# A change to a kernel

A Trainium2 kernel in Tile for eight cores. Each change is traced through the code before it is run; then its result is given, and at the end why.

## The inputs

From the reference program:

~~~python
D_MODEL = 1024
BATCH = 1
SEQ = 128
DEPTH = 2
DEC_BATCH = 1
DEC_SEQ = 256
PAST_LEN = 128
GRID_W = 64
HEAD_DIM = 64
D_ATT = D_MODEL // 2
D_CMLP = D_MODEL // 4
D_CONV = D_MODEL - D_ATT - D_CMLP
D_MIX = D_ATT + D_CMLP + D_CONV
H_ATT = D_ATT // HEAD_DIM
H_CMLP = D_CMLP // HEAD_DIM
CHUNK = 128
CONV_W = 3
NA_KH = 8
NA_KW = 16
NA_QB = 16
NA_KB = 32
D_IN = 3 * D_ATT + 2 * D_CMLP + 3 * D_CONV
D_FF = 2816
N_EXPERTS = 8
TOP_K = 2
N_MOD = 6
EPS = 1e-6
NEG_INF = -1e30
N_DENSE = (DEPTH + 1) // 2
N_MOE = DEPTH // 2
kernel_name = "hybrid_natten_gmlp_shortconv_dit_step"
_drawn_inputs = setup_float32
def setup_float32(seed: int = 0) -> dict:
    key = jax.random.key(0)
    ks = jax.random.split(key, 24)
    nrm = lambda k, shape, s: jax.random.normal(k, shape, jnp.float32) * s
    cache_shape = (DEC_BATCH, DEPTH, PAST_LEN, H_ATT, HEAD_DIM)
    return {
        'x_prompt': nrm(ks[0], (BATCH, SEQ, D_MODEL), 1.0),
        'x_sample': nrm(ks[1], (DEC_BATCH, DEC_SEQ, D_MODEL), 1.0),
        'cache_k': nrm(ks[2], cache_shape, 1.0),
        'cache_v': nrm(ks[3], cache_shape, 1.0),
        'c': nrm(ks[4], (DEC_BATCH, D_MODEL), 1.0),
        'c_ctx': nrm(ks[5], (D_MODEL,), 1.0),
        'w_ada': nrm(ks[6], (DEPTH, D_MODEL, N_MOD * D_MODEL), 0.5 * D_MODEL ** -0.5),
        'b_ada': nrm(ks[7], (DEPTH, N_MOD * D_MODEL), 0.01),
        'norm_g': 1.0 + nrm(ks[8], (DEPTH, 4, D_MODEL), 0.01),
        'w_in': nrm(ks[9], (DEPTH, D_MODEL, D_IN), D_MODEL ** -0.5),
        'w_out': nrm(ks[10], (DEPTH, D_MIX, D_MODEL), D_MIX ** -0.5),
        'rpb': nrm(ks[11], (DEPTH, H_ATT, 2 * NA_KH - 1, 2 * NA_KW - 1), 0.1),
        'g_v': 1.0 + nrm(ks[12], (DEPTH, D_CMLP), 0.01),
        'w_s': nrm(ks[13], (DEPTH, H_CMLP, CHUNK, CHUNK), CHUNK ** -0.5),
        'b_s': 1.0 + nrm(ks[14], (DEPTH, H_CMLP, CHUNK), 0.01),
        'w_conv': nrm(ks[15], (DEPTH, D_CONV, CONV_W), CONV_W ** -0.5),
        'w_ffn_gu': nrm(ks[16], (N_DENSE, D_MODEL, 2 * D_FF), D_MODEL ** -0.5),
        'w_ffn_d': nrm(ks[17], (N_DENSE, D_FF, D_MODEL), D_FF ** -0.5),
        'w_router': nrm(ks[18], (N_MOE, D_MODEL, N_EXPERTS), D_MODEL ** -0.5),
        'w_moe_gu': nrm(ks[19], (N_MOE, N_EXPERTS, D_MODEL, 2 * D_FF), D_MODEL ** -0.5),
        'w_moe_d': nrm(ks[20], (N_MOE, N_EXPERTS, D_FF, D_MODEL), D_FF ** -0.5),
    }
def setup_float32(seed=0):
    import zlib
    import numpy as np
    out = dict(_drawn_inputs(seed))
    spreads = {}
    factors = {'rpb': 200.0,
     'g_v': 141.561,
     'b_s': 200.0,
     'cache_k': 8.0,
     'cache_v': 5.527,
     'norm_g': 2.875}
    for name, (base, spread) in spreads.items():
        noise = np.random.default_rng([zlib.crc32(name.encode()), seed]).standard_normal(out[name].shape)
        drawn = base * np.exp(spread * noise) if base else spread * noise
        out[name] = __import__('jax').numpy.asarray(drawn.astype(out[name].dtype))
    for name, factor in factors.items():
        out[name] = (out[name] * factor).astype(out[name].dtype)
    return out
def setup_inputs():
    return {k: jnp.asarray(v).astype(jnp.bfloat16) for k, v in setup_float32(0).items()}
~~~

## The kernel

This version passes the check below. Parts that the changes do not touch are left out, as marked.

~~~python
import numpy as np
import ml_dtypes
import concourse.bass as bass
from concourse import mybir
BF = mybir.dt.bfloat16
F32 = mybir.dt.float32
I32 = mybir.dt.int32
ALU = mybir.AluOpType
AF = mybir.ActivationFunctionType
AX = mybir.AxisListType
GROUPS = [list(range(8))]
ALL = ("core_a", "core_b", "hbm")
PAIR = ("core_a", "core_b")
EPS = 1e-6
def input_shard_spec():
    return {
        "cache_k": (None, None, None, ALL, None),
        "cache_v": (None, None, None, ALL, None),
        "c": (None, ALL),
        "c_ctx": (ALL,),
        "w_ada": (None, ALL, None),
        "rpb": (None, ALL, None, None),
        "g_v": (None, ALL),
        "w_s": (None, PAIR, None, None),
        "b_s": (None, PAIR, None),
        "w_conv": (None, ALL, None),
        "w_ffn_d": (None, ALL, None),
        "w_moe_gu": (None, ALL, None, None),
        "w_moe_d": (None, ALL, None, None),
    }
def _window_mask():
    c = np.arange(64)
    start = np.clip(c - 8, 0, 48)
    valid = (c[None, :] >= start[:, None]) & (c[None, :] < start[:, None] + 16)
    m = np.where(valid, 0.0, -1e30).astype(np.float32)
    return np.tile(m, (2, 4)).astype(ml_dtypes.bfloat16)
def kernel(tc, ins, outs):
    nc = tc.nc
    V, S, G, T, SP = nc.vector, nc.scalar, nc.gpsimd, nc.tensor, nc.sync
    W = 384
    ident_d = nc.inline_tensor(np.eye(128).astype(ml_dtypes.bfloat16))
    mask_d = nc.inline_tensor(_window_mask())
    tri_d = nc.inline_tensor(np.triu(np.ones((48, 48)), 1).astype(ml_dtypes.bfloat16))
    eye8_d = nc.inline_tensor(np.eye(8).astype(np.float32))
    iota_d = nc.inline_tensor(np.tile(np.arange(1, W + 1), (48, 1)).astype(np.float16))
    scr = [nc.dram_tensor(f"toep{l}", [64, 7, 128], BF) for l in range(2)]
    pid = SP.partition_id()
    with (
        tc.sbuf_pool(name="keep", bufs=1) as keep,
        tc.sbuf_pool(name="ring", bufs=18) as ring,
        tc.sbuf_pool(name="tmp", bufs=2) as tmp,
        tc.psum_pool(name="ps", bufs=8) as psp,
    ):
        def ps(shape, dt=F32):
            n = int(np.prod(shape[1:]))
            full = psp.tile([128, 512 if dt == F32 else 1024], dt, name="ps", tag="ps")
            v = full[: shape[0], :n]
            if len(shape) == 3:
                v = v.rearrange("p (a b) -> p a b", a=shape[1])
            elif len(shape) == 4:
                v = v.rearrange("p (a b c) -> p a b c", a=shape[1], b=shape[2])
            return v
        def kt(shape, dt, name, tag=None):
            return keep.tile(shape, dt, name=name, tag=tag or name)
        hall = kt([128, 8, 8, 48], BF, "hall")
        rows = kt([48, 8, 1040], BF, "rows")
        frecv = kt([128, 8, 384], BF, "frecv")
        orecv = kt([128, 8, 48], BF, "orecv")
        m0r = kt([128, 8, 32], F32, "m0r")
        m1r = kt([128, 8, 64], F32, "m1r")
        m2r = kt([128, 8, 96], F32, "m2r")
        ssr = [kt([128, 8, 3], F32, f"ssr{l}") for l in range(2)]
        kvr = [kt([128, 8, 128], BF, f"kvr{l}") for l in range(2)]
        shared = [hall, rows, frecv, orecv, m0r, m1r, m2r, *ssr, *kvr]
        craw = kt([128, 2], BF, "craw")
        S.dma_start(out=craw[:, 0:1], in_=ins["c_ctx"][:].rearrange("(p o) -> p o", o=1))
        S.dma_start(out=craw[:, 1:2], in_=ins["c"][0, :].rearrange("(p o) -> p o", o=1))
        wada = {}
        def load_ada(l, j):
            t = ring.tile([128, 2048], BF, name="w", tag="w")
            SP.dma_start(out=t[:], in_=ins["w_ada"][l, :, j * 2048:(j + 1) * 2048])
            wada[l, j] = t
        load_ada(0, 0)
        ident = kt([128, 128], BF, "ident")
        S.dma_start(out=ident[:], in_=ident_d[:, :])
        stg1 = kt([96, 128], BF, "stg1", tag="stg1")
        S.dma_start(out=stg1[:], in_=ins["b_ada"][:, :].rearrange("l (n p) -> (l n) p", p=128))
        stg2 = kt([64, 128], BF, "stg2")
        S.dma_start(out=stg2[:], in_=ins["norm_g"][:, :, :].rearrange("l f (n p) -> (l f n) p", p=128))
        xr = kt([128, 3, 1024], BF, "xr", tag="b0")
        SP.dma_start(out=xr[:, 0, :], in_=ins["x_prompt"][0])
        SP.dma_start(out=xr[:, 1:3, :], in_=ins["x_sample"][0].rearrange("(t p) d -> p t d", p=128))
        xo = kt([48, 1024], BF, "xo", tag="rsend")
        def load_win(l):
            t = tmp.tile([128, 8, 352], BF, name="win", tag="win", bufs=1)
            w = ins["w_in"]
            offs = [(0, 64, 0), (512, 64, 64), (1536, 32, 128), (2048, 32, 160), (2304, 32, 192),
                    (2560, 32, 224), (1024, 64, 256), (1792, 32, 320)]
            for src, n, dst in offs:
                SP.dma_start(out=t[:, :, dst:dst + n],
                             in_=w[l, :, bass.ds(pid * n + src, n)].rearrange("(k p) c -> p k c", p=128))
            return t
        def load_wout(l):
            ts = []
            w = ins["w_out"]
            for j in range(4):
                t = ring.tile([128, 2, 1024], BF, name="w", tag="w")
                SP.dma_start(out=t[0:64], in_=w[l, 128 * j:128 * j + 128, :].rearrange("(r p) n -> p r n", p=64))
                SP.dma_start(out=t[64:96], in_=w[l, 512 + 64 * j:512 + 64 * j + 64, :].rearrange("(r p) n -> p r n", p=32))
                SP.dma_start(out=t[96:128], in_=w[l, 768 + 64 * j:768 + 64 * j + 64, :].rearrange("(r p) n -> p r n", p=32))
                ts.append(t)
            return ts
        wsr = kt([128, 2, 128], BF, "wsr")
        ckr = kt([128, 2, 64], BF, "ckr")
# ... lines 115 to 120 left out
        wcv = kt([32, 2, 3], BF, "wcv")
        mask = kt([128, 256], BF, "mask")
        toep2 = kt([128, 2, 2, 256], BF, "toep2")
        toep = [[toep2[:, l, t, :] for t in range(2)] for l in range(2)]
        pad = kt([64, 2, 7, 128], BF, "pad", tag="fs")
        G.memset(pad[:], 0.0)
        tri = kt([48, 48], BF, "tri")
        iot = kt([48, W], mybir.dt.float16, "iot")
        sel8 = kt([48, 8], F32, "sel8")
        wrr = kt([128, 8, 8], BF, "wrr")
        def load_toep_src():
            for l in range(2):
                SP.dma_start(out=pad[:, l, :, 48:79],
                             in_=ins["rpb"][l, 0:1, 4:11, :].broadcast_to([64, 7, 31]))
            for l in range(2):
                SP.dma_start(out=scr[l][:, :, :], in_=pad[:, l])
        def load_params():
            SP.dma_start(out=wsr[:], in_=ins["w_s"][:, 0].rearrange("l p q -> p l q"))
            SP.dma_start(out=ckr[:], in_=ins["cache_k"][0, :, :, 0, :].rearrange("l t d -> t l d"))
            SP.dma_start(out=cv2[:], in_=ins["cache_v"][0, :, :, 0, :].rearrange("l t d -> t l d"))
            SP.dma_start(out=gvb2[:], in_=ins["g_v"][:, :].unsqueeze(0).broadcast_to([128, 2, 32]))
            SP.dma_start(out=bsr2[:], in_=ins["b_s"][:, 0, :].unsqueeze(0))
            SP.dma_start(out=wcv[:], in_=ins["w_conv"][:, :, :].rearrange("l c j -> c l j"))
            SP.dma_start(out=mask[:], in_=mask_d[:, :])
        def load_toep(l):
            for h in range(2):
                for t in range(2):
                    src = bass.AP(scr[l], (3 - 2 * t - h) * 128 + 63, [[7 * 128 - 1, 64], [128, 4], [1, 64]])
                    SP.dma_start(out=toep2[h * 64:h * 64 + 64, l, t, :].rearrange("p (a b) -> p a b", a=4), in_=src)
        def load_moe_params():
            SP.dma_start(out=tri[:], in_=tri_d[:, :])
            SP.dma_start(out=iot[:], in_=iota_d[:, :])
            SP.dma_start(out=sel8[:], in_=eye8_d[bass.ds(pid, 1), :].broadcast_to([48, 8]))
            SP.dma_start(out=wrr[:], in_=ins["w_router"][0].rearrange("(k p) e -> p k e", p=128))
        ones = kt([128, 128], BF, "ones")
        V.memset(ones[:], 1.0)
        onem = kt([128, 1], BF, "onem")
        V.memset(onem[:], 1.0 / 1024)
        ones_f = kt([48, 128], F32, "ones_f")
# ... lines 160 to 165 left out
        load_toep(0)
        SP.dma_start(out=xo[0:16, :], in_=ins["x_prompt"][0, bass.ds(pid * 16, 16), :])
        SP.dma_start(out=xo[16:48, :], in_=ins["x_sample"][0, bass.ds(pid * 32, 32), :])
        load_ada(0, 1)
        load_ada(0, 2)
        wo0 = load_wout(0)
        wgu = []
        for j in range(4):
            t = ring.tile([128, 2, 704], BF, name="w", tag="w")
            for h in range(2):
                SP.dma_start(out=t[:, :, h * 352:h * 352 + 352],
                             in_=ins["w_ffn_gu"][0, 256 * j:256 * j + 256, bass.ds(pid * 352 + h * 2816, 352)].rearrange("(k p) c -> p k c", p=128))
            wgu.append(t)
        wfd = []
        t = ring.tile([128, 2, 1024], BF, name="w", tag="w")
        SP.dma_start(out=t[:], in_=ins["w_ffn_d"][0, 0:256, :].rearrange("(k p) n -> p k n", p=128))
        wfd.append(t)
        t = ring.tile([128, 2, 1024], BF, name="w", tag="w")
        SP.dma_start(out=t[0:96, 0, :], in_=ins["w_ffn_d"][0, 256:352, :])
        wfd.append(t)
        for j in range(3):
            load_ada(1, j)
        load_toep(1)
        load_moe_params()
        win1 = load_win(1)
        wo1 = load_wout(1)
        with tc.collective(replica_groups=GROUPS, shared_outs=[b[:] for b in shared], sems=16) as cc:
            semi = iter(range(16))
            def send(dst, src, pat, kind="repeat"):
                sem = cc.sems[next(semi)]
                inc = cc.remote_dma_broadcast_einops(dst, src, remote_sem=sem, **{kind: pat})
                cc.wait_inc(sem, inc, acquire=[dst])
            csil = kt([128, 2], F32, "csil")
            S.activation(csil[:], craw[:], AF.Silu)
            chl = kt([128, 4], BF, "chl")
            V.tensor_copy(chl[:, 0:2], csil[:])
            V.tensor_tensor(chl[:, 2:4], csil[:], chl[:, 0:2], ALU.subtract)
            bT = kt([128, 96], F32, "bT")
            p = ps([128, 96], BF)
            T.transpose(p, stg1[:], ident[0:96, 0:96])
            V.tensor_copy(bT[:], p)
            gT = kt([128, 2, 4, 8], F32, "gT")
            p = ps([128, 64], BF)
            T.transpose(p, stg2[:], ident[0:64, 0:64])
            V.tensor_copy(gT[:].rearrange("p a b c -> p (a b c)"), p)
            mod = [kt([128, 6, 8, 2], F32, f"mod{l}") for l in range(2)]
            def ada_part(l, j, msend, off):
                p = ps([128, 16, 4])
                w = wada[l, j]
                for n in range(16):
                    T.matmul(p[:, n, :], lhsT=w[:, n * 128:(n + 1) * 128], rhs=chl[:], start=True, stop=True)
                V.tensor_reduce(msend[:, off:off + 32].rearrange("p (n s) -> p n s", s=2),
                                p.rearrange("p n (h s) -> p n s h", h=2), AX.X, ALU.add)
            def ada_sum(l, i0, i1, recv):
                n = (i1 - i0) * 16
                mv = mod[l][:, i0:i1].rearrange("p i d s -> p (i d s)")
                V.tensor_reduce(mv, recv[:].rearrange("p r f -> p f r"), AX.X, ALU.add)
                bv = bT[:, l * 48 + i0 * 8:l * 48 + i1 * 8]
                V.tensor_tensor(mod[l][:, i0:i1].rearrange("p i d s -> p (i d) s"),
                                mod[l][:, i0:i1].rearrange("p i d s -> p (i d) s"),
                                bv.unsqueeze(2).broadcast_to([128, n // 2, 2]), ALU.add)
            m0s = kt([128, 32], F32, "m0s")
            ada_part(0, 0, m0s, 0)
            send(m0r[:], m0s[:], "R p f -> S p R f")
            ss = kt([128, 3], F32, "ss")
            xn = kt([128, 3, 1024], BF, "xn", tag="b1")
            for t in range(2):
                S.activation(xn[:, t, :], xr[:, t, :], AF.Square, accum_out=ss[:, t:t + 1])
            V.scalar_tensor_tensor(xn[:, 2, :], xr[:, 2, :], 1.0, xr[:, 2, :], ALU.mult, ALU.mult, accum_out=ss[:, 2:3])
            rx = kt([128, 3], F32, "rx")
            def rsqrt_mean(out, in_, scale, n):
                t = tmp.tile([128, 3], F32, name="rsm", tag="rsm")
                V.tensor_scalar(t[:in_.shape[0], :n], in_, scale, EPS, ALU.mult, ALU.add)
                G.tensor_tensor(out, t[:in_.shape[0], :n], mhalf[:in_.shape[0], :n], ALU.pow)
            rsqrt_mean(rx[:], ss[:], 1.0 / 1024, 3)
            for t in range(3):
                V.tensor_scalar(xn[:, t, :], xr[:, t, :], rx[:, t:t + 1], None, ALU.mult)
            pxn = [ps([128, 2, 384], BF) for _ in range(4)]
            for k in range(8):
                for t in range(3):
                    T.transpose(pxn[k // 2][:, k % 2, t * 128:(t + 1) * 128], xn[:, t, k * 128:(k + 1) * 128], ident[:])
            xT = kt([128, 8, 48], F32, "xT")
            ada_sum(0, 0, 2, m0r)
# ... lines 249 to 252 left out
            def gb(l, f):
                return gT[:, l, f, :].unsqueeze(2).broadcast_to([128, 8, 2])
            V.scalar_tensor_tensor(Am[0][:], mod[0][:, 1], 1.0, gb(0, 0), ALU.add, ALU.mult)
            hT0 = kt([128, 8, 384], BF, "hT0", tag="b2")
            for k in range(8):
                p = pxn[k // 2][:, k % 2, :]
                S.activation(hT0[:, k, 0:128], p[:, 0:128], AF.Identity,
                             scale=Am[0][:, k, 0:1], bias=mod[0][:, 0, k, 0:1])
                V.tensor_scalar(hT0[:, k, 128:384], p[:, 128:384],
                                Am[0][:, k, 1:2], mod[0][:, 0, k, 1:2], ALU.mult, ALU.add)
            wsT = [kt([128, 128], BF, f"wsT{l}") for l in range(2)]
            kcT = [kt([64, 128], BF, f"kcT{l}") for l in range(2)]
# ... lines 265 to 267 left out
            wrf = kt([128, 8, 8], F32, "wrf")
            V.tensor_copy(identf[:], ident[0:48, 0:48])
            def param_transforms():
                V.tensor_copy(wcf[:], wcv[:])
# ... lines 272 to 284 left out
            def mix_params(l):
                V.scalar_tensor_tensor(Af[l][:], mod[l][:, 4], 1.0, gb(l, 2), ALU.add, ALU.mult)
                V.tensor_tensor(Gm[l][:], mod[l][:, 2], gb(l, 1), ALU.mult)
                V.tensor_tensor(Gf[l][:], mod[l][:, 5], gb(l, 3), ALU.mult)
            def late_mods():
                m1s = kt([128, 64], F32, "m1s")
                for j in range(2):
                    ada_part(0, j + 1, m1s, 32 * j)
                send(m1r[:], m1s[:], "R p f -> S p R f")
                ada_sum(0, 2, 6, m1r)
                mix_params(0)
            def late_mods1():
                m2s = kt([128, 96], F32, "m2s")
                for j in range(3):
                    ada_part(1, j, m2s, 32 * j)
                send(m2r[:], m2s[:], "R p f -> S p R f")
                ada_sum(1, 0, 6, m2r)
                V.scalar_tensor_tensor(Am[1][:], mod[1][:, 1], 1.0, gb(1, 0), ALU.add, ALU.mult)
                mix_params(1)
            def split(fn):
                for s, a, b in ((0, 0, 16), (1, 16, 48)):
                    fn(s, slice(a, b))
            def mulvec(out, in_, vec):
                split(lambda s, c: V.tensor_tensor(out[:, :, c], in_[:, :, c], vec[:, :, s:s + 1].broadcast_to([128, 8, c.stop - c.start]), ALU.mult))
            def own_rms(src):
                sq = tmp.tile([128, 8, 48], BF, name="sq", tag="sq", bufs=1)
# ... lines 311 to 314 left out
                r = tmp.tile([48, 1], F32, name="rr", tag="rr")
                rsqrt_mean(r[:], pc, 1.0, 1)
                dg = tmp.tile([48, 48], F32, name="dgr", tag="dgr")
# ... lines 318 to 321 left out
            def rb(r):
                return r.unsqueeze(1).broadcast_to([128, 8, 48])
            def residual(y, Gvec):
                r = own_rms(y)
                yg = tmp.tile([128, 8, 48], F32, name="e0", tag="e0")
                mulvec(yg, y, Gvec)
                V.tensor_tensor(yg[:], yg[:], rb(r), ALU.mult)
                V.tensor_tensor(xT[:], xT[:], yg[:], ALU.add)
            def prenorm(Avec, shvec, out):
                r = own_rms(xT[:])
                xa = tmp.tile([128, 8, 48], F32, name="e0", tag="e0")
                mulvec(xa, xT, Avec)
                V.tensor_tensor(xa[:], xa[:], rb(r), ALU.mult)
                split(lambda s, c: V.tensor_tensor(out[:, :, c], xa[:, :, c], shvec[:, :, s:s + 1].broadcast_to([128, 8, c.stop - c.start]), ALU.add))
            def mixer(l, h, win, wo, mid):
                def proj(c0, m):
                    p = ps([m, 384])
                    for s, o, n in ((0, 0, 128), (1, 128, 256)):
                        for k in range(8):
                            T.matmul(p[:, o:o + n], lhsT=win[:, k, c0:c0 + m], rhs=h(k, s), start=k == 0, stop=k == 7)
                    return p
                pV = proj(256, 96)
                vmT = tmp.tile([32, 384], F32, name="vmT", tag="vmT", bufs=1)
                S.copy(vmT[:], pV[64:96])
                vT = tmp.tile([64, 384], BF, name="vT", tag="vT", bufs=1)
# ... lines 347 to 350 left out
                gvm = tmp.tile([128, 3, 32], F32, name="gvm", tag="gvm")
                S.activation(gvm[:], pG, AF.Gelu_apprx_tanh)
                pB = proj(128, 128)
                uG = tmp.tile([32, 384], F32, name="uG", tag="uG", bufs=1)
                S.activation(uG[:], pB[0:32], AF.Gelu_apprx_tanh)
                sqv = tmp.tile([128, 3, 32], F32, name="sqv", tag="sqv")
# ... lines 357 to 361 left out
                qT = tmp.tile([64, 384], BF, name="qT", tag="qT", bufs=1)
                S.mul(qT[:], pA[0:64], 0.125)
                kT = tmp.tile([64, 384], BF, name="kT", tag="kT", bufs=1)
# ... lines 365 to 370 left out
                vr = tmp.tile([128, 3, 64], BF, name="vr", tag="vr", bufs=1)
                V.tensor_copy(vr[:], pR)
                cgs = tmp.tile([32, 384], F32, name="cgs", tag="cgs", bufs=1)
                S.copy(cgs[:], pB[64:96])
                bgs = tmp.tile([32, 384], F32, name="bgs", tag="bgs", bufs=1)
                S.copy(bgs[:], pB[32:64])
                zp = tmp.tile([32, 388], BF, name="zp", tag="zp", bufs=1)
# ... lines 378 to 385 left out
                oT = tmp.tile([128, 8, 48], BF, name="oT", tag="oT", bufs=1)
                def blk(ap, off, n):
                    return ap[:, off:off + n].rearrange("p (r t) -> p r t", r=8)
                for a, b, off, n, o in nat:
# ... lines 390 to 410 left out
                for i, (pS, nk, vals, off) in enumerate(jobs):
                    nm = tmp.tile([128, 1], F32, name="nm", tag=f"nm{i}")
                    V.tensor_reduce(nm[:], pS, AX.X, ALU.max, negate=True)
                    P.append(tmp.tile([128, nk * 128], BF, name="P", tag=f"P{i}", bufs=1))
                    sm.append(tmp.tile([128, 1], F32, name="sm", tag=f"sm{i}"))
                    S.activation(P[i][:], pS, AF.Exp, bias=nm[:], accum_out=sm[i][:])
                st = tmp.tile([128, 3], F32, name="st", tag="st")
                V.tensor_reduce(st[:], ssr[l][:].rearrange("p r f -> p f r"), AX.X, ALU.add)
                rv = tmp.tile([128, 3], F32, name="rv", tag="rv")
                rsqrt_mean(rv[:], st[:], 1.0 / 256, 3)
                pPs = []
                for i, (pS, nk, vals, off) in enumerate(jobs):
                    rs = tmp.tile([128, 1], F32, name="rs", tag=f"rs{i}")
                    V.reciprocal(rs[:], sm[i][:])
                    dg = tmp.tile([128, 128], BF, name="dg", tag=f"dg{i}", bufs=1)
# ... lines 426 to 430 left out
                for i, (pS, nk, vals, off) in enumerate(jobs):
                    PT = tmp.tile([128, nk, 128], BF, name="PT", tag=f"PT{i}", bufs=1)
# ... lines 433 to 435 left out
                vmf = tmp.tile([128, 3, 32], F32, name="vmf", tag="vmf")
                V.tensor_tensor(vmf[:], gvm[:], rv[:].unsqueeze(2).broadcast_to([128, 3, 32]), ALU.mult)
                V.tensor_tensor(vmf[:], vmf[:], gvb[l].unsqueeze(1).broadcast_to([128, 3, 32]), ALU.mult)
                vmh = tmp.tile([128, 3, 32], BF, name="vmh", tag="vmh")
                V.tensor_copy(vmh[:], vmf[:])
                vml = tmp.tile([128, 3, 32], BF, name="vml", tag="vml")
# ... lines 442 to 451 left out
                S.copy(oT[0:64, :, 16:48], pO[:, 128:384].rearrange("p (r t) -> p r t", r=8))
                send(orecv[:], oT[:], "R p S f -> S p R f", "rearrange")
                pY2 = ps([128, 8, 48])
                for n in range(8):
                    for r in range(8):
                        T.matmul(pY2[:, n, :], lhsT=wo[r // 2][:, r % 2, n * 128:(n + 1) * 128], rhs=orecv[:, r, :], start=r == 0, stop=r == 7)
                send(kvr[l][:], kvs[:], "R p f -> S p R f")
                SP.dma_start(out=outs[2][0, l].rearrange("t h d -> t h d"), in_=kvr[l][:, :, 0:64])
                SP.dma_start(out=outs[3][0, l].rearrange("t h d -> t h d"), in_=kvr[l][:, :, 64:128])
                residual(pY2, Gm[l])
            def reduce_f():
                pF = ps([128, 384])
                for r in range(8):
                    T.matmul(pF, lhsT=ident[:], rhs=frecv[:, r, :], start=r == 0, stop=r == 7)
                return pF.rearrange("p (k t) -> p k t", k=8)
            mixer(0, lambda k, s: hT0[:, k, 128:384] if s else hT0[:, k, 0:128], win0, wo0, late_mods)
            hs = kt([128, 8, 48], BF, "hs0")
            prenorm(Af[0], mod[0][:, 3], hs)
            send(hall[:], hs[:], "R p k t -> S p R k t")
            late_mods1()
            aT = tmp.tile([128, 3, 384], BF, name="aTf", tag="aTf", bufs=1)
            for f in range(3):
                m = 128 if f < 2 else 96
                pg = ps([128, 8, 48])
                pu = ps([128, 8, 48])
                for k in range(8):
                    T.matmul(pg[:m], lhsT=wgu[k // 2][:, k % 2, f * 128:f * 128 + m], rhs=hall[:, :, k, :], start=k == 0, stop=k == 7)
                for k in range(8):
                    T.matmul(pu[:m], lhsT=wgu[k // 2][:, k % 2, 352 + f * 128:352 + f * 128 + m], rhs=hall[:, :, k, :], start=k == 0, stop=k == 7)
                g = tmp.tile([128, 384], F32, name="g", tag="g")
                S.activation(g[:m], pg[:m].rearrange("p a b -> p (a b)"), AF.Silu)
                V.tensor_tensor(aT[:m, f, :], g[:m], pu[:m].rearrange("p a b -> p (a b)"), ALU.mult)
            fs = kt([128, 8, 8, 48], BF, "fs")
            for n in range(8):
                p = ps([128, 8, 48])
                for f in range(3):
                    m = 128 if f < 2 else 96
                    T.matmul(p, lhsT=wfd[f // 2][:m, f % 2, n * 128:(n + 1) * 128], rhs=aT[:m, f, :], start=f == 0, stop=f == 2)
                (V.tensor_copy if n % 2 else S.copy)(fs[:, :, n, :], p)
            send(frecv[:].rearrange("p r (k t) -> p r k t", k=8), fs[:], "R p S k t -> S p R k t", "rearrange")
            residual(reduce_f(), Gf[0])
            hs1 = kt([128, 8, 48], BF, "hs1")
            prenorm(Am[1], mod[1][:, 0], hs1)
            send(hall[:], hs1[:], "R p k t -> S p R k t")
            mixer(1, lambda k, s: hall[:, :, k, 16:48] if s else hall[:, :, k, 0:16], win1, wo1, lambda: None)
            V.tensor_copy(wrf[:], wrr[:])
            hf = kt([128, 8, 48], F32, "hf")
            prenorm(Af[1], mod[1][:, 3], hf)
            hb = kt([128, 8, 48], BF, "hb")
            S.copy(hb[:], hf[:])
            pL = ps([48, 8])
            for k in range(8):
                T.matmul(pL, lhsT=hf[:, k, :], rhs=wrf[:, k, :], start=k == 0, stop=k == 7)
            rsend = kt([48, 1040], BF, "rsend", tag="rsend")
            p = ps([48, 1024], BF)
            for k in range(8):
                T.transpose(p[:, k * 128:(k + 1) * 128], hb[:, k, :], ident[:])
            V.tensor_copy(rsend[:, 0:1024], p)
            lg = tmp.tile([48, 8], F32, name="lg", tag="lg")
            V.tensor_copy(lg[:], pL)
            top = tmp.tile([48, 8], F32, name="top", tag="top")
            V.max(top[:], lg[:])
            nm1 = tmp.tile([48, 1], F32, name="nm1", tag="nm1")
            V.tensor_scalar(nm1[:], top[:, 0:1], -1.0, None, ALU.mult)
            ex = tmp.tile([48, 8], F32, name="ex", tag="ex")
            S.activation(ex[:], lg[:], AF.Exp, bias=nm1[:])
            sel = tmp.tile([48, 8], F32, name="sel", tag="sel")
            den = tmp.tile([48, 1], F32, name="den", tag="den")
            V.tensor_scalar(sel[:], lg[:], top[:, 1:2], None, ALU.is_ge)
            V.tensor_tensor(sel[:], sel[:], ex[:], ALU.mult)
            V.tensor_reduce(den[:], sel[:], AX.X, ALU.add)
            V.reciprocal(den[:], den[:])
            V.tensor_scalar(sel[:], sel[:], den[:], None, ALU.mult)
            V.tensor_copy(rsend[:, 1024:1032], sel[:])
            V.tensor_tensor(rsend[:, 1032:1040], sel[:], rsend[:, 1024:1032], ALU.subtract)
            send(rows[:], rsend[:], "R p f -> S p R f")
            gsel = kt([48, 8, 8], F32, "gsel")
            V.tensor_tensor(gsel[:], rows[:, :, 1024:1032], rows[:, :, 1032:1040], ALU.add)
            V.tensor_tensor(gsel[:], gsel[:], sel8[:].unsqueeze(1).broadcast_to([48, 8, 8]), ALU.mult)
            ge = kt([48, 8], F32, "ge")
            V.tensor_reduce(ge[:], gsel[:], AX.X, ALU.add)
            m01 = kt([48, 8], BF, "m01")
            V.tensor_scalar(m01[:], ge[:], 0.0, None, ALU.is_gt)
            mc = kt([48, 9], BF, "mc")
            zero8 = kt([48, 8], BF, "zero8")
            V.memset(zero8[:], 0.0)
            V.memset(mc[:, 0:1], 0.0)
            V.tensor_tensor_scan(mc[:, 1:9], m01[:], zero8[:], 0.0, ALU.add, ALU.add)
            pP = ps([48, 8])
            T.matmul(pP, lhsT=tri[:], rhs=m01[:], start=True, stop=False)
            T.matmul(pP, lhsT=ones[0:48, 0:48], rhs=mc[:, 0:8], start=False, stop=True)
            q1 = kt([48, 8], F32, "q1")
            V.scalar_tensor_tensor(q1[:], pP, 1.0, m01[:], ALU.add, ALU.mult)
            oneh = kt([48, 8, W], BF, "oneh", tag="b1")
            for r in range(8):
                V.tensor_scalar(oneh[:, r, :], iot[:], q1[:, r:r + 1], None, ALU.is_equal)
            he = kt([128, 8, W], BF, "he", tag="b0")
            for k in range(8):
                p = ps([128, W])
                for r in range(8):
                    T.matmul(p, lhsT=rows[:, r, k * 128:(k + 1) * 128], rhs=oneh[:, r, :], start=r == 0, stop=r == 7)
                (V.tensor_copy if k % 2 else S.copy)(he[:, k, :], p)
            am = kt([128, 22, W], BF, "am")
            for j in range(11):
                wg = ring.tile([128, 8, 256], BF, name="w", tag="w")
                SP.dma_start(out=wg[:], in_=ins["w_moe_gu"][0, 0, :, j * 256:(j + 1) * 256].rearrange("(k p) c -> p k c", p=128))
                wu = ring.tile([128, 8, 256], BF, name="w", tag="w")
                SP.dma_start(out=wu[:], in_=ins["w_moe_gu"][0, 0, :, 2816 + j * 256:2816 + (j + 1) * 256].rearrange("(k p) c -> p k c", p=128))
                for h2 in range(2):
                    pg = ps([128, W])
                    pu = ps([128, W])
                    for k in range(8):
                        T.matmul(pg, lhsT=wg[:, k, h2 * 128:(h2 + 1) * 128], rhs=he[:, k, :], start=k == 0, stop=k == 7)
                    for k in range(8):
                        T.matmul(pu, lhsT=wu[:, k, h2 * 128:(h2 + 1) * 128], rhs=he[:, k, :], start=k == 0, stop=k == 7)
                    g = tmp.tile([128, 384], F32, name="g", tag="g")
                    S.activation(g[:], pg, AF.Silu)
                    V.tensor_tensor(am[:, 2 * j + h2, :], g[:], pu, ALU.mult)
            gb16 = kt([48, 8], BF, "gb16")
            V.tensor_copy(gb16[:], ge[:])
            gb16l = kt([48, 8], BF, "gb16l")
            V.tensor_tensor(gb16l[:], ge[:], gb16[:], ALU.subtract)
            pg = ps([128, 3])
            for c in range(3):
                for r in range(8):
                    T.matmul(pg[:, c:c + 1], lhsT=oneh[:, r, c * 128:(c + 1) * 128], rhs=gb16[:, r:r + 1], start=r == 0, stop=False)
                    T.matmul(pg[:, c:c + 1], lhsT=oneh[:, r, c * 128:(c + 1) * 128], rhs=gb16l[:, r:r + 1], start=False, stop=r == 7)
            gsl = kt([128, 3], F32, "gsl")
            V.tensor_copy(gsl[:], pg)
            ohT = kt([128, 3, 384], BF, "ohT")
            for c in range(3):
                p = ps([128, 384], BF)
                for r in range(8):
                    T.transpose(p[:, r * 48:(r + 1) * 48], oneh[:, r, c * 128:(c + 1) * 128], ident[0:48, 0:48])
                V.tensor_copy(ohT[:, c, :], p)
            wmd = []
            for j in range(11):
                t = ring.tile([128, 2, 1024], BF, name="w", tag="w")
                SP.dma_start(out=t[:], in_=ins["w_moe_d"][0, 0, j * 256:(j + 1) * 256, :].rearrange("(k p) n -> p k n", p=128))
                wmd.append(t)
            pD = [[ps([128, 512]) for n in range(2)] for c in range(3)]
            for f in range(22):
                for c in range(3):
                    for n in range(2):
                        T.matmul(pD[c][n], lhsT=am[:, f, c * 128:(c + 1) * 128], rhs=wmd[f // 2][:, f % 2, n * 512:(n + 1) * 512], start=f == 0, stop=f == 21)
            fr = kt([128, 3, 1024], BF, "fr", tag="b2")
            for c in range(3):
                S.activation(fr[:, c, 0:512], pD[c][0], AF.Copy, scale=gsl[:, c:c + 1])
                V.tensor_scalar(fr[:, c, 512:1024], pD[c][1], gsl[:, c:c + 1], None, ALU.mult)
            for n in range(8):
                p = ps([128, 8, 48])
                for c in range(3):
                    T.matmul(p, lhsT=fr[:, c, n * 128:(n + 1) * 128], rhs=ohT[:, c, :], start=c == 0, stop=c == 2)
                (V.tensor_copy if n % 2 else S.copy)(fs[:, :, n, :], p)
            send(frecv[:].rearrange("p r (k t) -> p r k t", k=8), fs[:], "R p S k t -> S p R k t", "rearrange")
            residual(reduce_f(), Gf[1])
            xb = kt([128, 8, 48], BF, "xb")
            V.tensor_copy(xb[:], xT[:])
            p = ps([48, 1024], BF)
            for k in range(8):
                T.transpose(p[:, k * 128:(k + 1) * 128], xb[:, k, :], ident[:])
            osend = kt([48, 1024], BF, "osend", tag="rsend")
            S.copy(osend[:], p)
            send(rows[:, :, 0:1024], osend[:], "R p f -> S p R f")
            SP.dma_start(out=outs[0][0].rearrange("(r t) d -> t r d", t=16), in_=rows[0:16, :, 0:1024])
            S.dma_start(out=outs[1][0].rearrange("(r t) d -> t r d", t=32), in_=rows[16:48, :, 0:1024])
~~~

## The check

Each version is built for the chip and then run in the instruction-level simulator with its race detector on. The run must end, and the outputs must be finite and agree with the reference within bounds. A version can fail by a data race, a semaphore race, a deadlock, NaN or inf, wrong values, a read of memory that it has not written, or a refusal by the build. The simulator fills memory that was never written with NaN and refuses most reads of bytes that still belong to an earlier tile. Tile gives a tile its slot at its first write; tiles of one tag take their slots in the order in which the code first writes them, while other ready work may be reordered; a deadlock over slots is found when the kernel is built. The race detector takes semaphore waits and drains, with what follows from them, as order. Queue order serves between TensorE's matmuls and transposes, except in the row-tile case below; on another engine it does not order a compute instruction's write after an earlier compute instruction's read, whatever the distance. It also counts as data races, when nothing orders them, two engines on one PSUM bank and 32-partition quadrant, reads included; two matmuls from different row tiles of one tiling mode into one bank and quadrant; and two Pool instructions in which different Q7 cores both read or both write the same 16 partitions, the cores being counted from each operand's start partition. A wait on an engine's compute instruction covers its earlier compute instructions. Most reads of SBUF or PSUM bytes last written under another tensor's name are refused, padding included.

## Change 1, to the kernel above

~~~diff
--- before.py
+++ after.py
@@ -40,9 +40,9 @@
     W = 384
     ident_d = nc.inline_tensor(np.eye(128).astype(ml_dtypes.bfloat16))
     mask_d = nc.inline_tensor(_window_mask())
-    tri_d = nc.inline_tensor(np.triu(np.ones((48, 48)), 1).astype(ml_dtypes.bfloat16))
+    tri_d = nc.inline_tensor(np.triu(np.ones((128, 128)), 1).astype(ml_dtypes.bfloat16))
     eye8_d = nc.inline_tensor(np.eye(8).astype(np.float32))
-    iota_d = nc.inline_tensor(np.tile(np.arange(1, W + 1), (48, 1)).astype(np.float16))
+    iota_d = nc.inline_tensor(np.tile(np.arange(1, W + 1), (128, 1)).astype(np.float16))
     scr = [nc.dram_tensor(f"toep{l}", [64, 7, 128], BF) for l in range(2)]
     pid = SP.partition_id()
     with (
@@ -63,7 +63,7 @@
         def kt(shape, dt, name, tag=None):
             return keep.tile(shape, dt, name=name, tag=tag or name)
         hall = kt([128, 8, 8, 48], BF, "hall")
-        rows = kt([48, 8, 1040], BF, "rows")
+        rows = kt([128, 3, 1040], BF, "rows")
         frecv = kt([128, 8, 384], BF, "frecv")
         orecv = kt([128, 8, 48], BF, "orecv")
         m0r = kt([128, 8, 32], F32, "m0r")
@@ -124,9 +124,9 @@
         toep = [[toep2[:, l, t, :] for t in range(2)] for l in range(2)]
         pad = kt([64, 2, 7, 128], BF, "pad", tag="fs")
         G.memset(pad[:], 0.0)
-        tri = kt([48, 48], BF, "tri")
-        iot = kt([48, W], mybir.dt.float16, "iot")
-        sel8 = kt([48, 8], F32, "sel8")
+        tri = kt([128, 128], BF, "tri")
+        iot = kt([128, W], mybir.dt.float16, "iot")
+        sel8 = kt([128, 8], F32, "sel8")
         wrr = kt([128, 8, 8], BF, "wrr")
         def load_toep_src():
             for l in range(2):
@@ -150,7 +150,7 @@
         def load_moe_params():
             SP.dma_start(out=tri[:], in_=tri_d[:, :])
             SP.dma_start(out=iot[:], in_=iota_d[:, :])
-            SP.dma_start(out=sel8[:], in_=eye8_d[bass.ds(pid, 1), :].broadcast_to([48, 8]))
+            SP.dma_start(out=sel8[:], in_=eye8_d[bass.ds(pid, 1), :].broadcast_to([128, 8]))
             SP.dma_start(out=wrr[:], in_=ins["w_router"][0].rearrange("(k p) e -> p k e", p=128))
         ones = kt([128, 128], BF, "ones")
         V.memset(ones[:], 1.0)
@@ -191,6 +191,12 @@
         wo1 = load_wout(1)
         with tc.collective(replica_groups=GROUPS, shared_outs=[b[:] for b in shared], sems=16) as cc:
             semi = iter(range(16))
+            def send_rows(n, src):
+                sem = cc.sems[next(semi)]
+                inc = 0
+                for b in range(3):
+                    inc += cc.remote_dma_broadcast_einops(rows[:, b, 0:n], src[16 * b:16 * b + 16, 0:n], remote_sem=sem, repeat="R p f -> S (R p) f")
+                cc.wait_inc(sem, inc, acquire=[rows[:]])
             def send(dst, src, pat, kind="repeat"):
                 sem = cc.sems[next(semi)]
                 inc = cc.remote_dma_broadcast_einops(dst, src, remote_sem=sem, **{kind: pat})
@@ -524,34 +530,67 @@
             V.tensor_scalar(sel[:], sel[:], den[:], None, ALU.mult)
             V.tensor_copy(rsend[:, 1024:1032], sel[:])
             V.tensor_tensor(rsend[:, 1032:1040], sel[:], rsend[:, 1024:1032], ALU.subtract)
-            send(rows[:], rsend[:], "R p f -> S p R f")
-            gsel = kt([48, 8, 8], F32, "gsel")
+            send_rows(1040, rsend)
+            gsel = kt([128, 3, 8], F32, "gsel")
             V.tensor_tensor(gsel[:], rows[:, :, 1024:1032], rows[:, :, 1032:1040], ALU.add)
-            V.tensor_tensor(gsel[:], gsel[:], sel8[:].unsqueeze(1).broadcast_to([48, 8, 8]), ALU.mult)
-            ge = kt([48, 8], F32, "ge")
+            V.tensor_tensor(gsel[:], gsel[:], sel8[:].unsqueeze(1).broadcast_to([128, 3, 8]), ALU.mult)
+            ge = kt([128, 3], F32, "ge")
             V.tensor_reduce(ge[:], gsel[:], AX.X, ALU.add)
-            m01 = kt([48, 8], BF, "m01")
+            m01 = kt([128, 3], BF, "m01")
             V.tensor_scalar(m01[:], ge[:], 0.0, None, ALU.is_gt)
-            mc = kt([48, 9], BF, "mc")
-            zero8 = kt([48, 8], BF, "zero8")
-            V.memset(zero8[:], 0.0)
+            mc = kt([128, 4], BF, "mc")
+            zero3 = kt([128, 3], BF, "zero3")
+            V.memset(zero3[:], 0.0)
             V.memset(mc[:, 0:1], 0.0)
-            V.tensor_tensor_scan(mc[:, 1:9], m01[:], zero8[:], 0.0, ALU.add, ALU.add)
-            pP = ps([48, 8])
+            V.tensor_tensor_scan(mc[:, 1:4], m01[:], zero3[:], 0.0, ALU.add, ALU.add)
+            pP = ps([128, 3])
             T.matmul(pP, lhsT=tri[:], rhs=m01[:], start=True, stop=False)
-            T.matmul(pP, lhsT=ones[0:48, 0:48], rhs=mc[:, 0:8], start=False, stop=True)
-            q1 = kt([48, 8], F32, "q1")
+            T.matmul(pP, lhsT=ones[:], rhs=mc[:, 0:3], start=False, stop=True)
+            q1 = kt([128, 3], F32, "q1")
             V.scalar_tensor_tensor(q1[:], pP, 1.0, m01[:], ALU.add, ALU.mult)
-            oneh = kt([48, 8, W], BF, "oneh", tag="b1")
-            for r in range(8):
+            pC = ps([1, 1])
+            T.matmul(pC, lhsT=mc[:, 3:4], rhs=ones[:, 0:1], start=True, stop=True)
+            cnt = kt([1, 1], I32, "cnt")
+            V.tensor_scalar(cnt[:], pC, 1.0, None, ALU.max)
+            for eng in (T, S, V):
+                n = eng.value_load(cnt[0:1, 0:1], min_val=1, max_val=W)
+                eng.move_shape([eng.shape_register(0)], [[(1, n), (0, 1), (0, 1), (0, 1)]])
+            def dy(eng, ap):
+                return ap.shape_from_register(eng.shape_register(0))
+            def copy_dy(i, out, in_):
+                if i % 2:
+                    V.tensor_copy(dy(V, out), dy(V, in_))
+                else:
+                    S.activation(dy(S, out), dy(S, in_), AF.Copy)
+            oneh = kt([128, 3, W], BF, "oneh", tag="b1")
+            for r in range(3):
                 V.tensor_scalar(oneh[:, r, :], iot[:], q1[:, r:r + 1], None, ALU.is_equal)
             he = kt([128, 8, W], BF, "he", tag="b0")
             for k in range(8):
                 p = ps([128, W])
-                for r in range(8):
-                    T.matmul(p, lhsT=rows[:, r, k * 128:(k + 1) * 128], rhs=oneh[:, r, :], start=r == 0, stop=r == 7)
-                (V.tensor_copy if k % 2 else S.copy)(he[:, k, :], p)
+                for r in range(3):
+                    T.matmul(dy(T, p), lhsT=rows[:, r, k * 128:(k + 1) * 128], rhs=dy(T, oneh[:, r, :]), start=r == 0, stop=r == 2)
+                copy_dy(k, he[:, k, :], p)
+            gb16 = kt([128, 3], BF, "gb16")
+            V.tensor_copy(gb16[:], ge[:])
+            gb16l = kt([128, 3], BF, "gb16l")
+            V.tensor_tensor(gb16l[:], ge[:], gb16[:], ALU.subtract)
+            gsl = kt([128, 3], F32, "gsl")
+            ohT = kt([128, 3, 384], BF, "ohT")
+            def slot_maps():
+                pg = ps([128, 3])
+                for c in range(3):
+                    for r in range(3):
+                        T.matmul(pg[:, c:c + 1], lhsT=oneh[:, r, c * 128:(c + 1) * 128], rhs=gb16[:, r:r + 1], start=r == 0, stop=False)
+                        T.matmul(pg[:, c:c + 1], lhsT=oneh[:, r, c * 128:(c + 1) * 128], rhs=gb16l[:, r:r + 1], start=False, stop=r == 2)
+                V.tensor_copy(gsl[:], pg)
+                for c in range(3):
+                    p = ps([128, 384], BF)
+                    for r in range(3):
+                        T.transpose(p[:, r * 128:(r + 1) * 128], oneh[:, r, c * 128:(c + 1) * 128], ident[:])
+                    V.tensor_copy(ohT[:, c, :], p)
             am = kt([128, 22, W], BF, "am")
+            wmd = []
             for j in range(11):
                 wg = ring.tile([128, 8, 256], BF, name="w", tag="w")
                 SP.dma_start(out=wg[:], in_=ins["w_moe_gu"][0, 0, :, j * 256:(j + 1) * 256].rearrange("(k p) c -> p k c", p=128))
@@ -561,48 +600,37 @@
                     pg = ps([128, W])
                     pu = ps([128, W])
                     for k in range(8):
-                        T.matmul(pg, lhsT=wg[:, k, h2 * 128:(h2 + 1) * 128], rhs=he[:, k, :], start=k == 0, stop=k == 7)
+                        T.matmul(dy(T, pg), lhsT=wg[:, k, h2 * 128:(h2 + 1) * 128], rhs=dy(T, he[:, k, :]), start=k == 0, stop=k == 7)
                     for k in range(8):
-                        T.matmul(pu, lhsT=wu[:, k, h2 * 128:(h2 + 1) * 128], rhs=he[:, k, :], start=k == 0, stop=k == 7)
+                        T.matmul(dy(T, pu), lhsT=wu[:, k, h2 * 128:(h2 + 1) * 128], rhs=dy(T, he[:, k, :]), start=k == 0, stop=k == 7)
                     g = tmp.tile([128, 384], F32, name="g", tag="g")
-                    S.activation(g[:], pg, AF.Silu)
+                    S.activation(dy(S, g[:]), dy(S, pg), AF.Silu)
                     V.tensor_tensor(am[:, 2 * j + h2, :], g[:], pu, ALU.mult)
-            gb16 = kt([48, 8], BF, "gb16")
-            V.tensor_copy(gb16[:], ge[:])
-            gb16l = kt([48, 8], BF, "gb16l")
-            V.tensor_tensor(gb16l[:], ge[:], gb16[:], ALU.subtract)
-            pg = ps([128, 3])
-            for c in range(3):
-                for r in range(8):
-                    T.matmul(pg[:, c:c + 1], lhsT=oneh[:, r, c * 128:(c + 1) * 128], rhs=gb16[:, r:r + 1], start=r == 0, stop=False)
-                    T.matmul(pg[:, c:c + 1], lhsT=oneh[:, r, c * 128:(c + 1) * 128], rhs=gb16l[:, r:r + 1], start=False, stop=r == 7)
-            gsl = kt([128, 3], F32, "gsl")
-            V.tensor_copy(gsl[:], pg)
-            ohT = kt([128, 3, 384], BF, "ohT")
-            for c in range(3):
-                p = ps([128, 384], BF)
-                for r in range(8):
-                    T.transpose(p[:, r * 48:(r + 1) * 48], oneh[:, r, c * 128:(c + 1) * 128], ident[0:48, 0:48])
-                V.tensor_copy(ohT[:, c, :], p)
-            wmd = []
+                if j == 3:
+                    slot_maps()
             for j in range(11):
                 t = ring.tile([128, 2, 1024], BF, name="w", tag="w")
                 SP.dma_start(out=t[:], in_=ins["w_moe_d"][0, 0, j * 256:(j + 1) * 256, :].rearrange("(k p) n -> p k n", p=128))
                 wmd.append(t)
-            pD = [[ps([128, 512]) for n in range(2)] for c in range(3)]
-            for f in range(22):
-                for c in range(3):
-                    for n in range(2):
-                        T.matmul(pD[c][n], lhsT=am[:, f, c * 128:(c + 1) * 128], rhs=wmd[f // 2][:, f % 2, n * 512:(n + 1) * 512], start=f == 0, stop=f == 21)
+            fT = kt([128, 8, W], BF, "fT", tag="b1")
+            for n in range(8):
+                p = ps([128, W])
+                for f in range(22):
+                    T.matmul(dy(T, p), lhsT=wmd[f // 2][:, f % 2, n * 128:(n + 1) * 128], rhs=dy(T, am[:, f, :]), start=f == 0, stop=f == 21)
+                copy_dy(n, fT[:, n, :], p)
             fr = kt([128, 3, 1024], BF, "fr", tag="b2")
             for c in range(3):
-                S.activation(fr[:, c, 0:512], pD[c][0], AF.Copy, scale=gsl[:, c:c + 1])
-                V.tensor_scalar(fr[:, c, 512:1024], pD[c][1], gsl[:, c:c + 1], None, ALU.mult)
+                p = ps([128, 8, 128], BF)
+                for n in range(8):
+                    T.transpose(p[:, n, :], fT[:, n, c * 128:(c + 1) * 128], ident[:])
+                pf = p.rearrange("p a b -> p (a b)")
+                S.activation(fr[:, c, 0:512], pf[:, 0:512], AF.Copy, scale=gsl[:, c:c + 1])
+                V.tensor_scalar(fr[:, c, 512:1024], pf[:, 512:1024], gsl[:, c:c + 1], None, ALU.mult)
             for n in range(8):
-                p = ps([128, 8, 48])
+                p = ps([128, 384])
                 for c in range(3):
                     T.matmul(p, lhsT=fr[:, c, n * 128:(n + 1) * 128], rhs=ohT[:, c, :], start=c == 0, stop=c == 2)
-                (V.tensor_copy if n % 2 else S.copy)(fs[:, :, n, :], p)
+                (V.tensor_copy if n % 2 else S.copy)(fs[:, :, n, :].rearrange("p s (b t) -> p s b t", b=3), p.rearrange("p (b s t) -> p s b t", b=3, s=8))
             send(frecv[:].rearrange("p r (k t) -> p r k t", k=8), fs[:], "R p S k t -> S p R k t", "rearrange")
             residual(reduce_f(), Gf[1])
             xb = kt([128, 8, 48], BF, "xb")
@@ -612,6 +640,7 @@
                 T.transpose(p[:, k * 128:(k + 1) * 128], xb[:, k, :], ident[:])
             osend = kt([48, 1024], BF, "osend", tag="rsend")
             S.copy(osend[:], p)
-            send(rows[:, :, 0:1024], osend[:], "R p f -> S p R f")
-            SP.dma_start(out=outs[0][0].rearrange("(r t) d -> t r d", t=16), in_=rows[0:16, :, 0:1024])
-            S.dma_start(out=outs[1][0].rearrange("(r t) d -> t r d", t=32), in_=rows[16:48, :, 0:1024])
+            send_rows(1024, osend)
+            SP.dma_start(out=outs[0][0], in_=rows[:, 0, 0:1024])
+            for b in range(2):
+                S.dma_start(out=outs[1][0].rearrange("(r b t) d -> b r t d", r=8, b=2)[b], in_=rows[:, b + 1, 0:1024])
~~~

### Trace

1. Hunks in order.
   - `tri_d` and `iota_d` grow to 128 rows. `rows` becomes [128, 3, 1040] BF. `tri`, `iot`, `sel8` and their load grow to 128 partitions.
   - `send_rows` is new: three broadcasts on one semaphore of `cc.sems`, then one wait.
   - The routing tiles `gsel`, `ge`, `m01`, `mc`, `q1` go to 128 partitions and 3 blocks.
   - New `pC`, `cnt`, value loads on T, S and V, shape register 0, and helpers `dy` and `copy_dy`.
   - `oneh` (tag b1) becomes [128, 3, W]. `he` (b0) is written through `dy`.
   - `slot_maps` moves into the expert loop at `j == 3`.
   - Matmuls and Silu of the expert loop go through `dy`; the product into `am` does not.
   - The down product goes to a new `fT` (b1), which is transposed into `fr` (b2). `fs` is filled with permuted columns.
   - The output stores change to the block layout.

2. Space. `rows` shrinks from 16640 to 6240 bytes per partition and `oneh` from 6144 to 2304. `fT` is 8·384·2 = 6144 bytes, the size of `xn` on tag b1. `tri` grows by 160 bytes. The total falls.

3. Does the new exchange count right? For b = 0 the source is `src[0:16]`, for b = 1 `src[16:32]`, for b = 2 `src[32:48]`. Pattern `"R p f -> S (R p) f"` gives 8·16 = 128 partitions, matching `rows[:, b, 0:n]`. Each call adds to `inc`, and `cc.wait_inc(sem, inc, acquire=[rows[:]])` waits for the sum. Only the full sum is waited for, so no partial count is met. One `next(semi)` is used per exchange, as with the replaced `send`, so the number drawn from the sixteen is unchanged.

4. Can the last `send_rows(1024, osend)` overwrite a peer's `rows` while its matmuls for `he` still read them? Before it, each core waits for `frecv` from all peers. A peer's `fs` depends on its `he`, hence on its reads of `rows`, and `gsel` precedes `oneh`. The data chain through `frecv` and `xT` to `osend` orders it.

5. Token order. Partition 16s+t of block b is core s's local token 16b+t. After `fr`/`ohT`, column b·128+s·16+t of `p` goes to `fs[:, s, n, b·16+t]` through `"p (b s t) -> p s b t"`. First (0,0,0) gives column 0. A middle case s=3, b=1, t=2 gives column 178 and token 18. The last gives column 383 and token 47. Consistent.
   For the sample output, local token 16+16b'+t of core r is row 32r+16b'+t, which is `"(r b t) d -> b r t d"` with t=16. That destination is shaped [8, 16, 1024] against a source [128, 1024]. Element order agrees; whether the builder takes the shapes is unknown builder behaviour, and nothing is concluded from it.

6. Slot numbers. `tri` as lhsT sums partitions k < m inside a block; `ones` with `mc[:, 0:3]` adds the totals of lower blocks. `mc[:, 0:1]` is memset and the scan writes columns 1 to 3, so all four columns are written. `q1` is 1-based, matching `iot` from 1. The total is the sum over partitions of `mc[:, 3:4]`, which `pC` computes as [1, 1]. `cnt` is that total, at least 1, in int32. The PSUM write is fp32 by a matmul and the read is by VectorE, both legal. Counts are exact, being small integers.

7. What is n? There are 384 tokens with two experts each, so 768 assignments over eight cores. If every core had 384 the sum would be 3072. So some cores have n well below 384, 96 on average. n cannot be 384 on more than two cores.

8. Through `dy`, every access covers columns 0 to n−1, because `move_shape` sets `(1, n)` and three dims of count 1. For `he`, `copy_dy(k, he[:, k, :], p)` writes n columns, and `dy(T, he[:, k, :])` reads n columns. No unwritten byte there: is the source `p` also narrow? Yes, `dy(T, p)` wrote the same n.

9. Do the later readers stay within n? In the expert loop, take j=0, h2=0 and n=96 for illustration.
   - `T.matmul(dy(T, pu), ...)` writes columns 0 to 95 of a fresh bank tile.
   - `S.activation(dy(S, g[:]), dy(S, pg), AF.Silu)` writes columns 0 to 95 of a fresh `g`.
   - `V.tensor_tensor(am[:, 2 * j + h2, :], g[:], pu, ALU.mult)` carries no `dy`. It reads columns 0 to 383 of `g` and `pu`.
   Columns 96 to 383 of `g` have no writer in this tile. Both `g` slots were used by the dense layer's three trips, so those bytes hold an earlier tile's data. In `pu` the same columns hold whatever an earlier `ps` tile left in the bank, or were never written. No memset of `g` or of the bank appears in the printed code before it. The same happens at j=5 and at j=10.

10. Could names hide this, since every `g` tile is called "g" and every bank "ps"? The check speaks of bytes that still belong to an earlier tile, so the tile counts. Another full-width read follows: `copy_dy(n, fT[:, n, :], p)` writes n columns of each `fT[:, n, :]`, while `T.transpose(p[:, n, :], fT[:, n, c * 128:(c + 1) * 128], ident[:])` reads 128 full columns for c = 0, 1, 2. With 96 written, c=1 and c=2 read columns 128 to 383, written by none. On tag b1 those bytes were last written under `oneh` (first 2304 bytes) or `xn` (the rest). That is another name.

11. Would the numbers have been harmless? `am` beyond n is not read by the narrowed down matmuls, and `ohT` has zero rows for slots at or above n. Zero times a finite leftover vanishes, and `gsl` is zero there. That accounts for values only and writes none of the bytes.

12. Remaining places. `slot_maps` at `j == 3` reads `oneh` at full width; `V.tensor_scalar(oneh[:, r, :], iot[:], ...)` writes all 384 columns, so it closes. `fT` takes tag b1 after `oneh`'s last reader in `slot_maps`, which precedes it in the code and waits on nothing later; no slot cycle. The transpose output [128, 8, 128] BF is 2048 bytes, one bank, and S and V read it inside one tile's bank in turn; Tile serializes same-bank pairs. `gb16` and `gb16l` are written before `slot_maps` is called.

13. Weighing. The exchange, order and counts hold. Full-width reads of `g` and `pu` after n-column writes occur on every core with n below 384, at least six of the eight, on every schedule and at the first expert trip. The transpose of `fT` reads past n too, under different names. The forecast is a refused read of bytes not written under this tile; NaN arising from the same bytes would be the alternative form. The unequal shapes of the output stores are the only earlier-stage doubt, and nothing printed makes it a fault.

Verdict before the run: it reads memory that it has not written, or goes out of bounds (chance of passing: 5 in 100).

### Result

The version read memory that it had not written, or went out of bounds.

~~~text
concourse.bass_interp.WorkerFailure: Worker process crashed during simulation: 1 (exit code 1), 2 (exit code 1), 3 (exit code 1), 4 (exit code 1), 5 (exit code 1), 6 (exit code 1), 7 (exit code 1), 8 (exit code 1)
Worker 1 raised RuntimeError: Attempt to read data for sbuf tensor g_1487 (id: 232) accessed memory that's potentially conflicting with
- g_871 (line 487, id: 145)
(The other workers' errors are in this exception's `raised`, and on stderr.)
~~~

## Trying a fix

Step 9 found this fault: `g_1487` is the tile whose unwritten columns `V.tensor_tensor` reads; `g_871`, to which line 487 and id 145 belong, is the earlier tile there. Its `pu` columns need cover too. Zeroed SBUF operands supply it, since `in1` takes no register shape.

~~~diff
--- before.py
+++ after.py
@@ -591,4 +591,8 @@
                     V.tensor_copy(ohT[:, c, :], p)
             am = kt([128, 22, W], BF, "am")
+            gz = [kt([128, W], F32, f"gz{i}") for i in range(2)]
+            uz = [kt([128, W], F32, f"uz{i}") for i in range(2)]
+            for z in gz + uz:
+                V.memset(z[:], 0.0)
             wmd = []
             for j in range(11):
@@ -604,7 +608,7 @@
                     for k in range(8):
                         T.matmul(dy(T, pu), lhsT=wu[:, k, h2 * 128:(h2 + 1) * 128], rhs=dy(T, he[:, k, :]), start=k == 0, stop=k == 7)
-                    g = tmp.tile([128, 384], F32, name="g", tag="g")
-                    S.activation(dy(S, g[:]), dy(S, pg), AF.Silu)
-                    V.tensor_tensor(am[:, 2 * j + h2, :], g[:], pu, ALU.mult)
+                    S.activation(dy(S, gz[h2][:]), dy(S, pg), AF.Silu)
+                    copy_dy(1, uz[h2][:], pu)
+                    V.tensor_tensor(am[:, 2 * j + h2, :], gz[h2][:], uz[h2][:], ALU.mult)
                 if j == 3:
                     slot_maps()
@@ -614,4 +618,5 @@
                 wmd.append(t)
             fT = kt([128, 8, W], BF, "fT", tag="b1")
+            V.memset(fT[:], 0.0)
             for n in range(8):
                 p = ps([128, W])
~~~

Each core's n is fixed, so columns past n of `gz`, `uz` and `fT` stay zero, and every full-width read meets bytes written under its own tile. The four tiles add 6144 bytes per partition, less than the 10400 that `rows` gave up. `fT` waits only for earlier readers of `oneh`, and no exchange count changes. The remaining risk is a later fault hidden by this early stop, such as the output stores or the second `rows` exchange. Chance of passing: 80 in 100.

The patched version passed the check.

The pass confirms the patch as a whole; it was not run on a chip. It cures the fault for the check and keeps the narrowed matmuls, giving up the product's direct read of `pu` for a Vector copy each trip. The `uz` copies were not tested alone, so no printed run shows that `pu` needs cover too; for it that rests on the check's stated rule. "`in1` takes no register shape" rests on no printed run. The code shows no other place to mend.

## Why change 1 failed

The rule is the checker's: for most reads a tile's bytes must be written under that tile before the read, and a shape register narrows only the operands that carry it. Before the change, the Silu wrote `g[:]` in full and the matmuls wrote all W columns of `pg` and `pu`, so the full-width product was covered. The product past n lands in `am` columns that `dy(T, am[:, f, :])` never reads; the columns of `fT` past n hold finite leftovers of `oneh` or `xn`, which meet zeros in `gsl` and `ohT`.

On a chip. Only the checker objects to this; by the code and the pages no harm to the result on a chip follows (not run).

The trace in hindsight. Step 9 decided it, after step 7 bounded n; 768, 3072, the average 96 and the limit of two cores recount correctly.

That the transpose of `fT` reads past n, under different names, follows from the code; change 1 stopped at `g`, and the patched version clears `fT` first.

Step 10's doubt whether equal names hide the conflict is settled: they do not. Step 5's open doubt about the unequal store shapes is settled by the patched version, which keeps those stores and passes.

To carry over. When a change narrows writes through a shape register, check every later reader of the same fresh tile for the same narrowing, or for an earlier write under that tile that covers the rest. A full-width operand with neither reads bytes that tile never wrote, even if its result is unused.
